# A change to a kernel

A Trainium2 kernel in raw Bass. Each change is traced through the code before it is run; then its result is given, and at the end why.

## The inputs

From the reference program:

~~~python
D_MODEL = 1024
BATCH = 1
SEQ = 512
DEPTH = 2
DEC_BATCH = 1
DEC_SEQ = 64
PAST_LEN = 1024
CHUNK = 64
HEAD_DIM = 64
A_HEADS = 4
A_WIDTH = A_HEADS * HEAD_DIM
A_BAND_CHUNKS = 8
A_WINDOW = A_BAND_CHUNKS * CHUNK
REL_MAX = 128
REL_SIZE = REL_MAX + CHUNK
B_HEADS = 8
B_WIDTH = B_HEADS * HEAD_DIM
Q_BLOCK = 128
C_GROUPS = 4
C_GROUP_W = 64
C_WIDTH = C_GROUPS * C_GROUP_W
C_CHUNK = 128
N_BRANCH = 3
P_TOTAL = 3 * A_WIDTH + 3 * B_WIDTH + B_HEADS + 2 * C_WIDTH + N_BRANCH * D_MODEL
D_FF = 2752
FFN_RES = 0.5
N_MOD = 9
RMS_EPS = 1e-6
NEG_INF = -1e30
FORGET_BIAS_INIT = 3.0
kernel_name = "hybrid_streaming_encoder_step"
_drawn_inputs = setup_inputs
def setup_inputs(seed: int = 0) -> dict:
    key = jax.random.key(seed)
    ks = jax.random.split(key, 26)
    def nrm(k, shape, s=1.0):
        return jax.random.normal(k, shape, jnp.float32) * s
    a_rows = min(A_WINDOW, PAST_LEN)
    return {
        "x_prompt": nrm(ks[0], (BATCH, SEQ, D_MODEL)),
        "x_sample": nrm(ks[1], (DEC_BATCH, DEC_SEQ, D_MODEL)),
        "c_prompt": nrm(ks[2], (BATCH, D_MODEL)),
        "c_sample": nrm(ks[3], (DEC_BATCH, D_MODEL)),
        "cache_a_k": nrm(ks[4], (DEPTH, DEC_BATCH, a_rows, A_HEADS, HEAD_DIM)),
        "cache_a_v": nrm(ks[5], (DEPTH, DEC_BATCH, a_rows, A_HEADS, HEAD_DIM)),
        "cache_b_k": nrm(ks[6], (DEPTH, DEC_BATCH, PAST_LEN, B_HEADS, HEAD_DIM)),
        "cache_b_v": nrm(ks[7], (DEPTH, DEC_BATCH, PAST_LEN, B_HEADS, HEAD_DIM)),
        "cache_b_logf": jax.nn.log_sigmoid(FORGET_BIAS_INIT + nrm(ks[8], (DEPTH, DEC_BATCH, PAST_LEN, B_HEADS))),
        "w_ada": nrm(ks[9], (DEPTH, D_MODEL, N_MOD * D_MODEL), 0.5 * D_MODEL ** -0.5),
        "b_ada": nrm(ks[10], (DEPTH, N_MOD * D_MODEL), 0.02),
        "norm_g": 1.0 + nrm(ks[11], (DEPTH, 6, D_MODEL), 0.01),
        "ffn_w1": nrm(ks[12], (DEPTH, 2, D_MODEL, 2 * D_FF), D_MODEL ** -0.5),
        "ffn_w2": nrm(ks[13], (DEPTH, 2, D_FF, D_MODEL), D_FF ** -0.5),
        "w_in": nrm(ks[14], (DEPTH, D_MODEL, P_TOTAL), D_MODEL ** -0.5),
        "b_forget": FORGET_BIAS_INIT + nrm(ks[15], (DEPTH, B_HEADS), 0.1),
        "b_gate": nrm(ks[16], (DEPTH, N_BRANCH * D_MODEL), 0.02),
        "a_rel_bias": nrm(ks[17], (DEPTH, A_HEADS, REL_SIZE), 0.5),
        "c_vnorm_g": 1.0 + nrm(ks[18], (DEPTH, C_WIDTH), 0.01),
        "c_spatial_w": nrm(ks[19], (DEPTH, C_GROUPS, C_CHUNK, C_CHUNK), C_CHUNK ** -0.5),
        "c_spatial_b": 1.0 + nrm(ks[20], (DEPTH, C_GROUPS, C_CHUNK), 0.1),
        "w_br_a": nrm(ks[21], (DEPTH, A_WIDTH, D_MODEL), A_WIDTH ** -0.5),
        "w_br_b": nrm(ks[22], (DEPTH, B_WIDTH, D_MODEL), B_WIDTH ** -0.5),
        "w_br_c": nrm(ks[23], (DEPTH, C_WIDTH, D_MODEL), C_WIDTH ** -0.5),
        "w_out": nrm(ks[24], (DEPTH, D_MODEL, D_MODEL), D_MODEL ** -0.5),
    }
def setup_inputs(seed=0):
    import zlib
    import numpy as np
    out = dict(_drawn_inputs(seed))
    spreads = {}
    factors = {'cache_b_logf': 46.388,
     'norm_g': 5.156,
     'b_gate': 8.0,
     'a_rel_bias': 3.011,
     'c_vnorm_g': 22.884,
     'cache_b_v': 3.444,
     'b_forget': 4.128}
    for name, (base, spread) in spreads.items():
        noise = np.random.default_rng([zlib.crc32(name.encode()), seed]).standard_normal(out[name].shape)
        drawn = base * np.exp(spread * noise) if base else spread * noise
        out[name] = jnp.asarray(drawn.astype(out[name].dtype))
    for name, factor in factors.items():
        out[name] = (out[name] * factor).astype(out[name].dtype)
    return out
~~~

## The kernel

This version passes the check below. Parts that the changes do not touch are left out, as marked.

~~~python
import itertools
import numpy as np
import concourse.bass as bass
from concourse import mybir
F32 = mybir.dt.float32
F32R = mybir.dt.float32r
ACT = mybir.ActivationFunctionType
ALU = mybir.AluOpType
AXX = mybir.AxisListType.X
P = 128
D_MODEL = 1024
SEQ = 512
DEC = 64
TOK = SEQ + DEC
HALF = TOK // 2
DEPTH = 2
PAST = 1024
A_WIN = 512
HD = 64
# ... lines 20 to 24 left out
KD = D_MODEL // P
KF = -(-D_FF // P)
N_MOD = 9
# ... lines 28 to 35 left out
TWINS = UNITS // 2
# ... lines 37 to 49 left out
ALIGN = 128
GAP = 512
TRI = 3 * KD
CHUNK_TILES = KD
CHUNK_COLS = CHUNK_TILES * P
# ... lines 55 to 61 stand in the diff
assert 2 * TAIL == P
CHUNKS = [("f1a", F1_CHUNKS), ("f2a", KF), ("tri", 3 * (NP + 1)), ("uc", 2), ("gate", 4 * KD), ("out", KD),
          ("f1b", F1_CHUNKS), ("f2b", KF)]
NORMED = 5
F1_GROUPS = KF - 2 - JOINS
TRI_PAIRS = [0, 1, 2] + [(g + T + 1) % 2 for T in range(1, NP + 1) for g in range(3)]
GROUPS = [("f1a", F1_GROUPS, F1_GROUPS), ("f2a", KD // 2, KD // 2), ("tri", TRI_PAIRS.count(0), TRI_PAIRS.count(1)), ("uc", 1, 1),
          ("gate", 3 * KD, 3 * KD), ("out", 4, 3), ("f1b", F1_GROUPS, F1_GROUPS), ("f2b", KD // 2, KD // 2)]
N_MODS = DEPTH * N_MOD
FIRST_MODS = (1, 0)
# ... lines 72 to 80 stand in the diff
    half, units, at = 0, [], {}
    for stage, first, second in ADA_STAGES:
        at[stage] = len(units)
        for part, mods in ((0, first), (1, second)) if first else ():
            half ^= part
            units += [(stage, half, m * KD + t) for m in mods for t in range(KD)]
    at[None] = len(units)
    return units, at
# ... lines 89 to 113 stand in the diff
    return {1: (1, 1), 2: (1, 2), 3: (1, 2), 5: (1, 1), 6: (1, 2), 7: (1, 2)}.get(m, (0, 0))
def running(counts):
    at, base = [0] * (len(counts[0]) - 1), {}
    for name, *n in counts:
        base[name] = tuple(at)
        at = [x + y for x, y in zip(at, n)]
# ... lines 120 to 123 left out
def chunk(l, ph, i):
    return l * CHUNK_N + CHUNK_AT[ph][0] + i
def raw_loads(c):
    i = c % CHUNK_N
    for at in (chunk(0, "f1a", f1_chunk(JOIN0)), chunk(0, "f1b", f1_chunk(JOIN0))):
        if at <= i < at + 4 * JOINS:
            return (1, 1, 2, int(i - at < 4 * JOINS - 4))[(i - at) % 4]
    return 1
# ... lines 132 to 137 stand in the diff
def chunk_cols(c):
    return GATE_COLS if c % CHUNK_N == chunk(0, "tri", GATE_AT) else CHUNK_COLS
def f2_tiles(o):
# ... lines 141 to 149 left out
BANDS_AT = 2
# ... lines 151 to 162 left out
H_GROUPS = ((0, 1), (1, 2), (2, 4), (4, 6), (6, 8))
# ... lines 164 to 188 left out
def is_last(l, j):
    return l == DEPTH - 1 and j == 2
# ... lines 191 to 194 left out
        self.sem = nc.alloc_semaphore(name)
        self.per_layer, self.slots, self.step = per_layer, slots, step
    def done(self, l, n):
        return (l * self.per_layer + n + 1) * self.step + self.slots
# ... lines 199 to 213 left out
    for at in (17, 21, 14, 5, 3, 2, 22, 18, 10, 7, 6):
# ... lines 215 to 219 left out
    done, end = STAGE_ENDS[st - 1] if st else LEAD, st * TRI + (part + 1) * KD
    for step, n in enumerate(stage_work(st)):
# ... lines 222 to 250 left out
def build_program(nc, ins, outs):
    arena = [(nc.sbuf_base + 31) // 32 * 32]
    def sb(name, shape, dt=F32, at=None):
        n = int(np.prod(shape[1:])) * 4
        if at is None and n >= ALIGN * SLOTS:
            arena[0] = (arena[0] + ALIGN - 1) // ALIGN * ALIGN
        if at is None:
            at = arena[0]
            arena[0] += (n + 31) // 32 * 32
# ... lines 260 to 265 stand in the diff
    w_lo = sb("w_lo", [P, SLOTS, CHUNK_COLS], F32R)
    w_in = sb("w_raw", [P, SLOTS, CHUNK_COLS], at=w_at)
# ... lines 268 to 273 stand in the diff
    const = sb("const", [P, NCONST, P])
    x_at = arena[0]
# ... lines 276 to 278 left out
    arena[0] = xl_at + KD * XW * 4
# ... lines 280 to 295 left out
    big = arena[0] + (ALIGN - arena[0]) % (2 * ALIGN)
    hid_hi = sb("hid_hi", [P, KF, TOK], F32R, at=big)
    hid_lo = sb("hid_lo", [P, KF - 1, TOK], F32R, at=big + KF * TOK * 4)
    sil = sb("sil", [P, KF, TOK], at=big)
# ... lines 300 to 309 stand in the diff
    start_bands = sb("start_bands", [P, TOK], at=big + 5 * TOK * 4)
    first_at = big + 7 * TOK * 4
    ada_first = sb("ada_first", [P, 4, KD, ADA_K], at=first_at)
# ... lines 313 to 327 left out
    at = [att]
# ... lines 329 to 362 left out
    ps = nc.alloc_psum_tensor("ps", [P, 8, 512], F32)
    pair = [ps[:, 2 * p:2 * p + 2, 0:HALF] for p in range(4)]
# ... lines 365 to 371 stand in the diff
    score = [ps[:, 4, :], ps[:, 5, :]]
    turned = ps[:, 6, :]
    f_sum = ps[:, 4, P:2 * P]
    def sample_score(e):
        return score[e] if e < 2 else turned
# ... lines 377 to 382 stand in the diff
    f_sample = nc.dram_tensor("f_sample", (DEPTH, B_HEADS, DEC), F32, kind="Internal").ap()
    def two(ap):
# ... lines 385 to 387 left out
    S = lambda *a, **k: Signal(nc, *a, **k)
    raw_full = [S(f"raw_full{s}", 0, step=16) for s in range(SLOTS)]
    hi_ready = S("hi_ready", 0)
    lo_ready = S("lo_ready", 0)
    chunk_done = S("chunk_done", 0)
# ... lines 393 to 399 stand in the diff
    c_rows_out = S("c_rows_out", 0, step=16)
    c_half_in = S("c_half_in", 0, step=16)
# ... lines 402 to 412 left out
    part_taken = S("part_taken", 2 * JOINS)
    joined = S("joined", 2 * JOINS * 7)
    sil_half = S("sil_half", 2 * JOINS)
    hid_joined = S("hid_joined", 2 * JOINS)
    t_sum = S("t_sum", 2 * 4)
    t_high = S("t_high", 2 * 4)
# ... lines 419 to 443 left out
    h_ready = S("h_ready", 6 * len(H_GROUPS))
# ... lines 445 to 510 left out
    def h_index(j, b, k):
        return (j * 2 + b) * len(H_GROUPS) + next(i for i, (k0, k1) in enumerate(H_GROUPS) if k0 <= k < k1)
    def shifts(l, n):
        at = (l * N_MOD + 3 * n) * KD
        return ada_all[:, at:at + KD, :]
    def following(l, j):
        return (l, j + 1) if j < 2 else (l + 1, 0)
# ... lines 518 to 523 left out
    def _(sp):
# ... lines 525 to 534 left out
        def row_of(name, index):
            return ins[name][index:index + 1, :, :].rearrange("a p n -> (a p) n")
        def mixer_inputs(l):
            sp.wait_ge(ada_used.sem, ada_used.done(0, ADA_ENDS[l, "f2a"] - 1))
# ... lines 539 to 548 left out
        def load(l, ph, i, src, index):
            c = chunk(l, ph, i)
            if c >= SLOTS:
                sp.wait_ge(chunk_done.sem, chunk_done.done(0, c - SLOTS))
# ... lines 553 to 555 left out
        def load_joined(l, ab, i):
# ... lines 557 to 564 left out
            for v, parts in enumerate(loads):
                slot = (c + v) % SLOTS
                sp.wait_ge(chunk_done.sem, chunk_done.done(0, c + v - SLOTS))
                spare_read(l, ab, c + v)
                if parts is None:
                    sp.dma_start(w_in[:, slot, :].rearrange("p (a n) -> p a n", a=2),
                                 ins["f1"][at:at + 2, :, 0:n].rearrange("a p n -> p a n")
                                 ).then_inc(raw_full[slot].sem, 16)
                else:
                    for to, src in parts:
                        sp.dma_start(w_in[:, slot, to:to + n], src).then_inc(raw_full[slot].sem, 16)
        def spare_read(l, ab, c):
            i, v = divmod(c - SLOTS - chunk(l, "f1" + ab, f1_chunk(JOIN0)) - 3, 4)
            if v == 0 and 0 <= i < JOINS - 1:
                sp.wait_ge(w_sum.sem, w_sum.done(l, 4 * (joined_index(ab, JOIN0) + i + 1) + 2))
        def load_f1(l, ab, i):
# ... lines 581 to 584 left out
                return
            else:
                halves = (0, 1)
# ... lines 588 to 593 stand in the diff
            sp.dma_start(tail_ug[TAIL:P, :], tail_gu[0:TAIL, :]).then_inc(tail_in.sem, 16)
        first_ada(*FIRST_PARTS[0])
        for l in range(DEPTH):
# ... lines 597 to 605 left out
            for name, out in (("cache_a_k", "roll_k"), ("cache_a_v", "roll_v")):
                sp.dma_start(outs[out][l:l + 1, :, :], ins[name][l:l + 1, DEC:A_WIN, :]).then_inc(roll_out.sem, 16)
            for i in range(KF):
# ... lines 609 to 614 stand in the diff
                    mixer_inputs(l)
            for i in (0, 1):
                load(l, "uc", i, ins["uc"], l * 2 + i)
# ... lines 618 to 621 left out
            for i in range(KF):
                load_f1(l, "b", i)
            for i in range(KF):
# ... lines 625 to 630 stand in the diff
                sp.dma_start(outs["h"][:, k0:k1, columns(b)], h[:, k0:k1, columns(b)]).then_inc(out_h.sem, 16)
    @block.tensor
    def _(pe):
        credits(pe, [prob_turned, o_summed])
        mm, turn_in = nc.tensor.matmul, nc.tensor.transpose
        def split_tile(out, c, t, hi, lo, cols, first, last, halves=BOTH):
# ... lines 637 to 655 left out
        def whole_chunk(l, ph, i, p, group, hi, lo, cols, gate=None):
# ... lines 657 to 663 left out
            r.then_inc(chunk_done.sem, 1)
        def chunk_pair(l, ph, i, pairs, cols, ab):
# ... lines 666 to 668 left out
            for k in range(KD):
                for s in (0, 1):
                    r = split_tile(pairs[s], c + s, k, x_hi[:, k, :], x_lo[:, k, :], cols, k == 0, k == KD - 1)
                    if k == KD - 1:
                        r.then_inc(chunk_done.sem, 1)
                if k < KD - 1:
                    r.then_inc(x_read.sem, 1)
        def joined_pair(l, ab, i):
            ph, n = "f1" + ab, joined_index(ab, i)
            c = chunk(l, ph, f1_chunk(i))
            def part(j, v, half, hi, lo):
                slot, bank = (c + v) % SLOTS, join_bank(i, j)
                for k in range(half_k):
                    at = (half * half_k + k) * P
                    wh, wl = w_hi[:, slot, at:at + P], w_lo[:, slot, at:at + P]
                    for m, (w, moved) in enumerate(((wh, hi(k)), (wh, lo(k)), (wl, hi(k)))):
                        r = mm(ps[:, bank, 0:HALF], w, moved, start=k == 0 and m == 0,
                               stop=k == half_k - 1 and m == 2)
                return r
# ... lines 688 to 694 stand in the diff
            if i == JOIN0:
                pe.wait_ge(hid_ready.sem, hid_ready.done(l, (ab == "b") * (NORMED + 1) + NORMED - 1))
            else:
                pe.wait_ge(joined.sem, joined.done(l, 7 * (n - 1) + 4))
# ... lines 699 to 701 left out
            part(1, 0, 1, *t_block(2)).then_inc(chunk_done.sem, 1)
# ... lines 703 to 706 left out
            part(3, 1, 1, *t_block(3)).then_inc(chunk_done.sem, 1)
# ... lines 708 to 712 left out
            part(5, 2, 1, *x_block(half_k, 0)).then_inc(chunk_done.sem, 1)
            chunk_ready(c + 3)
            if i == JOIN0:
# ... lines 716 to 721 stand in the diff
        def sum_of_y(l, j, b):
            pe.wait_ge(y_added.sem, y_added.done(l, last_piece(j, b)))
# ... lines 724 to 744 left out
        def x_tiles(l, ph, n, b, group, ks):
            for k in ks:
                pe.wait_ge(x_ready.sem, x_ready.done(l, x_index(n, b, k)))
                for s in group:
                    r = x_half(l, ph, s, k, b)
                    if b and k == KD - 1:
                        r.then_inc(chunk_done.sem, 1)
# ... lines 752 to 801 left out
        def first_ada(i):
            m, half = FIRST_PARTS[i]
# ... lines 804 to 813 left out
        def ffn(l, ab, n):
# ... lines 815 to 819 left out
            whole_chunk(l, ph, 3, 1, 1, x_hi, x_lo, moving,
                        gate=(lambda t: t == BANDS_AT and sum_of_h(*((l, n - 1) if n else (l - 1, 2))))
# ... lines 822 to 830 left out
            for i in range(NORMED, KF):
                if JOIN0 <= i < JOIN1:
                    joined_pair(l, ab, i)
                    continue
                if i == JOIN1:
# ... lines 836 to 841 stand in the diff
            at = 0 if ab == "a" else KF + KD
            for o in range(KD - 1):
                p, group = y_pair(n, o)
                pair_free(l, ph, p, group)
                for t in f2_tiles(o):
# ... lines 847 to 856 left out
                    if t % CHUNK_TILES == CHUNK_TILES - 1:
                        r.then_inc(chunk_done.sem, 1)
# ... lines 859 to 863 left out
            for b in BOTH:
                for t in f2_tiles(o):
# ... lines 866 to 877 left out
                    if b and t % CHUNK_TILES == CHUNK_TILES - 1:
                        r.then_inc(chunk_done.sem, 1)
            if is_last(l, n):
                last_sum_of_y(l, n)
        def out_products(l):
            for i in range(KD - 3):
                whole_chunk(l, "out", i, *y_pair(1, i), m_hi, m_lo, split_columns,
                            gate=(lambda t: pe.wait_ge(prod_lo.sem, prod_lo.done(l, KF + t))) if i == 0 else None)
# ... lines 886 to 948 left out
        def before_pairs(l):
# ... lines 950 to 981 left out
            for T in (0, 1):
                for n, hh in itertools.product(range(4), (0, 1)):
                    g, rows = 2 * T + hh, slice(HD * hh, HD * hh + HD)
                    mm(ps[rows, 5 + T, n * P:(n + 1) * P], v_tok_c[:, n, g * HD:(g + 1) * HD], w_mix[:, g, :],
                       start=True, stop=True)
                for hh in (0, 1):
                    g, rows = 2 * T + hh, slice(HD * hh, HD * hh + HD)
# ... lines 989 to 992 left out
        def stage(l, st, cached, seg0, work):
            base = st * UNITS
            def scores(pair_no, e=0):
                _, i, m, _, _, segs = unit_shape(2 * pair_no, cached)
# ... lines 997 to 1005 left out
                for hh in (0, 1):
                    rows = slice(hh * HD, hh * HD + HD)
# ... lines 1008 to 1015 left out
            def turn(u):
                hh, i, m, nk, nb, _ = unit_shape(u, cached)
# ... lines 1018 to 1037 left out
            def weigh(pair_no):
                n, u = st * TWINS + pair_no, 2 * pair_no
                _, i, m, nk, nb, _ = unit_shape(u, cached)
# ... lines 1041 to 1045 left out
                for b in range(nb):
                    w = min(P, nk - b * P)
                    for hh in (0, 1):
                        cols = slice(hh * HD, hh * HD + HD)
# ... lines 1050 to 1111 left out
        def merge(l):
            for m in range(KD):
# ... lines 1114 to 1124 left out
                for t0, t1, p, group in ((0, 2, 1, 1), (2, 6, 0, 2), (6, 8, 1, 2)):
# ... lines 1126 to 1128 left out
                    r.then_inc(branch_done.sem if t1 < KD else chunk_done.sem, 1)
# ... lines 1130 to 1147 left out
    def _(act):
        credits(act, [prob_t_ready, acc_free[0]])
        A, copy = nc.scalar.activation, nc.scalar.copy
        begun = [0]
        def split_hi():
# ... lines 1153 to 1161 left out
            copy(w_hi[:, c % SLOTS, :], w_in[:, c % SLOTS, :]).then_inc(hi_ready.sem, 1)
        def high_of_joined(l, ab, i, v):
            c = begun[0]
            assert c == chunk(l, "f1" + ab, f1_chunk(i) + v)
            begun[0] += 1
            act.wait_ge(w_sum.sem, w_sum.done(l, 4 * joined_index(ab, i) + (0, 1, 3, 2)[v]))
            n = CHUNK_COLS if v < 3 else CHUNK_COLS // 2
# ... lines 1169 to 1175 stand in the diff
        def joined_parts(l, ab, i):
            ph, n = "f1" + ab, joined_index(ab, i)
            act.wait_ge(half_done.sem, half_done.done(l, 3 * n))
            copy(sil[:, i, columns(0)], ps[:, join_bank(i, 0), 0:HALF]).then_inc(part_taken.sem, 1)
            if i > JOIN0:
                high_of_joined(l, ab, i, 2)
            if i == JOIN0:
                act.wait_ge(acc_free[1].sem, acc_free[1].done(l, GROUP_AT[ph][1] + f1_group(1, i - 1)))
                copy(hid_hi[:, i - 1, :], hid[:, i - 1, :]).then_inc(prod_hi.sem, 1)
# ... lines 1185 to 1192 left out
            act.wait_ge(joined.sem, joined.done(l, 7 * n + 6))
# ... lines 1194 to 1196 left out
        def chunk_over(l, ph, i):
            act.wait_ge(chunk_done.sem, chunk_done.done(0, chunk(l, ph, i)))
        def ffn_up(l, ab):
            ph, at = "f1" + ab, (0 if ab == "a" else KF + KD)
            mine, first = (0, 0) if ab == "a" else (NORMED + 1, 3)
# ... lines 1202 to 1211 left out
            for i in range(NORMED):
                if i == 1 and not l and ab == "a":
                    split_hi()
                if i < 2:
                    act.wait_ge(g_scaled.sem, g_scaled.done(l, first + i))
                elif i < NORMED - 1:
                    act.wait_ge(acc_free[0].sem, acc_free[0].done(l, GROUP_AT[ph][0] + f1_group(0, i)))
                else:
# ... lines 1220 to 1223 left out
                    act.wait_ge(g_scaled.sem, g_scaled.done(l, first + 2))
# ... lines 1225 to 1227 left out
                act.wait_ge(hid_ready.sem, hid_ready.done(l, mine + i))
                copy(hid_hi[:, i, :], hid[:, i, :]).then_inc(prod_hi.sem, 1)
# ... lines 1230 to 1234 left out
                elif i == 2:
                    split_hi()
                    for k in range(KD // 2, KD):
# ... lines 1238 to 1243 stand in the diff
                if JOIN0 <= i < JOIN1:
                    joined_parts(l, ab, i)
# ... lines 1246 to 1255 left out
                act.wait_ge(chunk_done.sem, chunk_done.done(0, chunk(l, ph, f1_chunk(i))))
# ... lines 1257 to 1263 left out
                copy(hid_hi[:, i, :], hid[:, i, :]).then_inc(prod_hi.sem, 1)
# ... lines 1265 to 1268 left out
            act.wait_ge(hid_ready.sem, hid_ready.done(l, mine + NORMED))
            copy(hid_hi[:, KF - 1, :], tail_hid[:, :]).then_inc(prod_hi.sem, 1)
# ... lines 1271 to 1369 left out
        def ffn_down(l, ab, j):
# ... lines 1371 to 1380 left out
            def half(b, o):
# ... lines 1382 to 1389 left out
        def out_down(l):
# ... lines 1391 to 1393 left out
            def half(b, i):
# ... lines 1395 to 1464 left out
        def stage(l, st, cached, seg0, o_tile, last):
# ... lines 1466 to 1470 left out
            def expo(u):
                hh, i, m, nk, nb, _ = unit_shape(u, cached)
# ... lines 1473 to 1476 left out
            def take_turned(u):
                hh, i, m, nk, nb, _ = unit_shape(u, cached)
# ... lines 1479 to 1499 left out
            def take_o(pair_no):
                _, i, m, _, _, _ = unit_shape(2 * pair_no, cached)
# ... lines 1502 to 1551 left out
        for half in (0, 1):
# ... lines 1553 to 1581 left out
    def _(dve):
        credits(dve, [acc_free[1], y_added, scores_taken, o_taken])
        V = nc.vector
        begun = [0]
        def split_lo():
# ... lines 1587 to 1600 left out
            V.tensor_tensor(w_lo[:, s, :], w_in[:, s, :], w_hi[:, s, :], ALU.subtract).then_inc(lo_ready.sem, 1)
        def low_of_joined(l, ab, i, v):
# ... lines 1603 to 1606 left out
            dve.wait_ge(w_sum.sem, w_sum.done(l, 4 * joined_index(ab, i) + (1, 3, 3, 3)[v]))
            dve.wait_ge(hi_ready.sem, hi_ready.done(0, c))
            V.tensor_tensor(w_lo[:, s, 0:n], w_in[:, s, 0:n], w_hi[:, s, 0:n], ALU.subtract).then_inc(lo_ready.sem, 1)
        def low_of_t(l, ab, order):
# ... lines 1611 to 1617 stand in the diff
            c = chunk(l, ph, f1_chunk(i))
            s1, u2 = sil[:, i, columns(0)], sil[:, i, columns(1)]
            c21, u3 = hid[:, i, columns(0)], hid[:, i, columns(1)]
            if part == 0:
                dve.wait_ge(part_taken.sem, part_taken.done(l, n))
                dve.wait_ge(half_done.sem, half_done.done(l, 3 * n + 1))
                out, base, j = u2, s1, 2
            elif part == 1:
                dve.wait_ge(chunk_done.sem, chunk_done.done(0, c))
                dve.wait_ge(joined.sem, joined.done(l, 7 * n))
                out, base, j = u3, u2, 1
            elif part == 2:
                dve.wait_ge(chunk_done.sem, chunk_done.done(0, c + 1))
                dve.wait_ge(joined.sem, joined.done(l, 7 * n + 1))
# ... lines 1632 to 1635 left out
            elif part == 4:
                dve.wait_ge(joined.sem, joined.done(l, 7 * n + 2))
                out, base, j = u3, u3, 4
            elif part == 5:
                dve.wait_ge(chunk_done.sem, chunk_done.done(0, c + 2))
                out, base, j = s1, s1, 5
            else:
                dve.wait_ge(chunk_done.sem, chunk_done.done(0, c + 3))
                dve.wait_ge(joined.sem, joined.done(l, 7 * n + 3))
                out, base, j = u2, u2, 6
            V.tensor_tensor(out, base, ps[:, join_bank(i, j), 0:HALF], ALU.add if part else ALU.subtract
                            ).then_inc(joined.sem, 1)
        def product_of_joined(l, ab, i):
            n = joined_index(ab, i)
            dve.wait_ge(sil_half.sem, sil_half.done(l, n))
            dve.wait_ge(joined.sem, joined.done(l, 7 * n + 4))
            V.scalar_tensor_tensor(out=hid[:, i, :], in0=hid[:, i, :], scalar=-1.0, in1=sil[:, i, :],
                                   op0=ALU.mult, op1=ALU.mult).then_inc(hid_joined.sem, 1)
        def low_of_hid(l, ab, i):
            dve.wait_ge(prod_hi.sem, prod_hi.done(l, (0 if ab == "a" else KF + KD) + i))
            V.tensor_tensor(hid_lo[:, i, :], hid[:, i, :], hid_hi[:, i, :], ALU.subtract).then_inc(prod_lo.sem, 1)
# ... lines 1657 to 1683 left out
        def ada(l, ph, n):
            for u in range(modulated[0], min(modulated[0] + n, ADA_ENDS[l, ph])):
# ... lines 1686 to 1696 stand in the diff
        def modulated_all(l, ph):
            assert modulated[0] == ADA_ENDS[l, ph], (l, ph, modulated[0])
        def ffn_up(l, ab):
            ph, at = "f1" + ab, (0 if ab == "a" else KF + KD)
            mine, first = (0, 0) if ab == "a" else (NORMED + 1, 3)
            if l or ab == "b":
                norm_of_h(*((l, 1) if ab == "b" else (l - 1, 2)))
            for i in range(NORMED):
                if i == 0:
# ... lines 1706 to 1712 left out
                    dve.wait_ge(chunk_done.sem, chunk_done.done(0, chunk(l, ph, 3)))
# ... lines 1714 to 1717 left out
                elif i < NORMED - 1:
                    if i == 3:
                        dve.wait_ge(chunk_done.sem, chunk_done.done(0, chunk(l, ph, 6)))
# ... lines 1721 to 1724 left out
                    dve.wait_ge(chunk_done.sem, chunk_done.done(0, chunk(l, ph, 2 * i + 1)))
# ... lines 1726 to 1728 left out
                else:
# ... lines 1730 to 1733 left out
                    dve.wait_ge(chunk_done.sem, chunk_done.done(0, chunk(l, ph, 2 * i + 1)))
# ... lines 1735 to 1737 left out
                dve.wait_ge(sil_ready.sem, sil_ready.done(l, mine + i))
# ... lines 1739 to 1743 left out
                if i == 1:
                    dve.wait_ge(chunk_done.sem, chunk_done.done(0, chunk(l, ph, 4)))
# ... lines 1746 to 1752 left out
            for i in range(NORMED, KF - 1):
# ... lines 1754 to 1756 left out
                if i == NORMED:
# ... lines 1758 to 1761 left out
                    low_of_t(l, ab, 3)
                    low_of_joined(l, ab, JOIN0, 1)
# ... lines 1764 to 1770 stand in the diff
                if i == JOIN0 - 1:
                    low_of_joined(l, ab, JOIN0, 3)
                else:
# ... lines 1774 to 1780 stand in the diff
            dve.drain()
            dve.sem_inc(tail_made.sem, 1)
            split_lo()
            modulated_all(l, ph)
            dve.wait_ge(sil_ready.sem, sil_ready.done(l, mine + NORMED))
# ... lines 1786 to 1788 left out
            V.tensor_tensor(upper, tail_hid[TAIL:P, :], upper, ALU.subtract).then_inc(prod_lo.sem, 1)
# ... lines 1790 to 1812 left out
        def low_shift(l, n, index):
            dve.wait_ge(shift_high.sem, index)
# ... lines 1815 to 1826 stand in the diff
            if not is_last(l, j):
                low_shift(*following(l, j), shift_high.done(l, j))
# ... lines 1829 to 1835 left out
        def norm_of_y(l, j, b, step):
            cols, n = columns(b), (2 * j + b) * 3 + step
# ... lines 1838 to 1855 left out
        def scale_z(l, j, b, i):
            k0, k1 = H_GROUPS[i]
            r1 = rms[:, R1:R1 + 1, columns(b)].to_broadcast((P, k1 - k0, HALF))
            if i == 0:
                dve.wait_ge(y_norm_step.sem, y_norm_step.done(l, (2 * j + b) * 3 + 2))
# ... lines 1861 to 1866 stand in the diff
        def x_low(l, n, b, k):
            dve.wait_ge(x_high.sem, x_high.done(l, x_index(n, b, k)))
            for _, g, part in spans((b,)):
# ... lines 1870 to 1981 left out
        def ada_add(i):
            m, half = FIRST_PARTS[i]
            dve.wait_ge(ada_turned.sem, ada_turned.done(0, i))
            k0 = m * KD + half * KD // 2
            mine = ada_all[:, k0:k0 + KD // 2, :]
# ... lines 1987 to 1998 left out
        def fold_pre(l, n):
            for g in (0, 1):
                V.scalar_tensor_tensor(out=pre_scale[:, n, :, g], in0=modulation(l, 3 * n + 1, g), scalar=1.0,
                                       in1=norm_g[:, l, 2 * n, :], op0=ALU.add, op1=ALU.mult)
            dve.drain()
# ... lines 2004 to 2153 left out
        def stage(l, st, cached, seg0, o_tile, last):
# ... lines 2155 to 2214 left out
            def take_o(pair_no):
                _, i, m, _, _, _ = unit_shape(2 * pair_no, cached)
                n, cols = st * TWINS + pair_no, slice(i * P, i * P + m)
# ... lines 2218 to 2268 left out
                    dve.wait_ge(chunk_done.sem, chunk_done.done(0, chunk(l, "gate", 4 * m + br)))
# ... lines 2270 to 2286 left out
                dve.wait_ge(chunk_done.sem, chunk_done.done(0, chunk(l, "gate", 4 * m + 3)))
# ... lines 2288 to 2351 left out
    def _(pool):
        pool.sem_inc(kv_free.sem, kv_free.slots)
        def dma(dst, src, signal):
            nc.gpsimd.dma_start(dst, src).then_inc(signal.sem, 16)
        def row_of(name, index):
            return ins[name][index:index + 1, :, :].rearrange("a p n -> (a p) n")
# ... lines 2358 to 2363 left out
        def sum_of_w(l, ab, i, order):
# ... lines 2365 to 2374 left out
            elif order == 2:
                pool.wait_ge(w_sum.sem, w_sum.done(l, at + 1))
                pool.wait_ge(chunk_done.sem, chunk_done.done(0, c + 3 - SLOTS))
# ... lines 2378 to 2384 left out
        def t_sums(l, ab):
            n = (ab == "b") * 4
            pool.wait_ge(x_full_made.sem, x_full_made.done(l, (ab == "b") * KD + KD - 1))
            x00, x01 = x_full[:, 0:half_k, columns(0)], x_full[:, 0:half_k, columns(1)]
# ... lines 2389 to 2399 stand in the diff
            t_sums(l, ab)
            for i in range(JOIN0, JOIN1):
# ... lines 2402 to 2404 left out
        def ada_loads(l, ph, begin=0, end=None):
            first, last = ADA_AT[l, ph], ADA_ENDS[l, ph]
            for u in range(first + begin, last if end is None else first + end):
                _, half, n = ADA_UNITS[u]
                cols = slice(half * ADA_K, (half + 1) * ADA_K)
                if c_changes(u):
# ... lines 2411 to 2419 stand in the diff
            dma(cache_v[:, 0:n // P, :].rearrange("p t n -> p (t n)"), row_of("cv_" + ab, index), cv_in)
        def strip_rows(l, a):
            dma(strip[:, :, :].rearrange("p a n -> p (a n)"), row_of("strip", l * A_PAIRS + a), strip_in)
# ... lines 2423 to 2425 left out
        def sample_decay_rows(l, b):
            for hh in (0, 1):
                rows, g = slice(hh * HD, hh * HD + HD), b * 2 + hh
# ... lines 2429 to 2446 left out
        def stage(l, st, k_tile, v_tile, after):
# ... lines 2448 to 2497 left out
def tiles(w, k_tiles, chunks):
    n, rows, cols = w.shape
# ... lines 2500 to 2502 left out
def layout(v):
# ... lines 2504 to 2511 left out
    ada = f["w_ada"].reshape(DEPTH, KD, P, N_MOD, D_MODEL).transpose(0, 3, 1, 2, 4)
    first = ada.reshape(N_MODS * KD, P, D_MODEL)[0:RING_FROM].reshape(2, KD, P, 2, ADA_K)
# ... lines 2514 to 2521 left out
    g["f1"] = tiles(w1, KD, 1)
# ... lines 2523 to 2534 left out
    for first, heads in ((3 * A_HEADS * HD, B_HEADS), (0, A_HEADS)):
# ... lines 2536 to 2545 left out
    g["gate"] = tiles(np.concatenate([gl, br], 2).transpose(0, 1, 3, 2, 4).reshape(DEPTH, D_MODEL, -1), KD, 1)
# ... lines 2547 to 2563 left out
    for ab, heads, n in (("a", A_HEADS, A_WIN), ("b", B_HEADS, PAST)):
# ... lines 2565 to 2571 left out
def kernel(**inputs):
# ... lines 2573 to 2576 left out
    ins = {k: nc.dram_tensor(f"in_{k}", a.shape, mybir.dt.from_np(a.dtype), kind="ExternalInput").ap()
# ... lines 2578 to 2588 left out
    def sample(t, heads, before=None):
# ... lines 2590 to 2599 left out
~~~

## The check

Each version is built for the chip and then run in the instruction-level simulator with its race detector on. The run must end, and the outputs must be finite and agree with the reference within bounds. A version can fail by a data race, a semaphore race, a deadlock, NaN or inf, wrong values, a read of memory that it has not written, or a refusal by the build. The simulator fills memory that was never written with NaN and refuses most reads of bytes that still belong to an earlier tile. The race detector takes semaphore waits and drains, with what follows from them, as order. Queue order serves between TensorE's matmuls and transposes, except in the row-tile case below; on another engine it does not order a compute instruction's write after an earlier compute instruction's read, whatever the distance. It also counts as data races, when nothing orders them, two engines on one PSUM bank and 32-partition quadrant, reads included; two matmuls from different row tiles of one tiling mode into one bank and quadrant; and two Pool instructions in which different Q7 cores both read or both write the same 16 partitions, the cores being counted from each operand's start partition. A wait on an engine's compute instruction covers its earlier compute instructions. Most reads of SBUF or PSUM bytes last written under another tensor's name are refused, padding included.

## Change 1, to the kernel above

~~~diff
--- before.py
+++ after.py
@@ -55,7 +55,7 @@
 GATE_AT, GATE_COLS = 3, KD * P // 4
 SLOTS = 5
 F1_LOADS = 2 * KF - 1
-JOIN0, JOIN1 = 6, 13
+JOIN0, JOIN1 = 6, 17
 JOINS = JOIN1 - JOIN0
 F1_CHUNKS = F1_LOADS + 2 * JOINS
 TAIL = D_FF - (KF - 1) * P
@@ -72,9 +72,9 @@
 RING_FROM = 2 * KD
 FIRST_PARTS = [(m, half) for m in FIRST_MODS for half in (0, 1)]
 ADA_K = D_MODEL // 2
-ADA_STAGES = [((0, "f1a"), (2, 4), (2, 4)), ((0, "f2a"), (3, 5, 7), (3, 5)), ((0, "gate"), (6, 7), (6,)),
-              ((0, "f1b"), (8, 10), (8, 10)), ((0, "f2b"), (9, 11), (9, 11)), ((1, "f1a"), (12, 13), (12, 13)),
-              ((1, "f2a"), (14, 16), (14, 16)), ((1, "gate"), (15,), (15,)), ((1, "f1b"), (17,), (17,)),
+ADA_STAGES = [((0, "f1a"), (2,), (2,)), ((0, "f2a"), (4, 3, 5, 7), (4, 3, 5)), ((0, "gate"), (7, 6), (6,)),
+              ((0, "f1b"), (8,), (8,)), ((0, "f2b"), (9, 10, 12, 13), (9, 10, 12)), ((1, "f1a"), (11,), (11,)),
+              ((1, "f2a"), (14, 15), (13, 14, 15)), ((1, "gate"), (16,), (16,)), ((1, "f1b"), (17,), (17,)),
               ((1, "f2b"), (), ())]
 AFTER_PAIRS = ((0, "gate"), (1, "gate"))
 def ada_units():
@@ -89,25 +89,30 @@
 ADA_UNITS, ADA_AT = ada_units()
 ADA_ENDS = {stage: min(a for a in ADA_AT.values() if a > ADA_AT[stage]) if mods else ADA_AT[stage]
             for stage, mods, _ in ADA_STAGES}
+def ada_slots(u):
+    return 2 if ADA_UNITS[u][0][1] == "gate" else 4
+ADA_SLOT = [(u - ADA_AT[stage]) % ada_slots(u) for u, (stage, _, _) in enumerate(ADA_UNITS)]
+ADA_TURN = [ADA_SLOT[:u].count(slot) for u, slot in enumerate(ADA_SLOT)]
+def ada_before(u):
+    return max((v for v in range(u) if ADA_SLOT[v] == ADA_SLOT[u]), default=None)
 def c_loads(u):
     return sum(c_changes(v) for v in range(u + 1))
 def c_changes(u):
     stage, half, _ = ADA_UNITS[u]
     return u == 0 or half != ADA_UNITS[u - 1][1] or (u == ADA_AT[stage] and stage in AFTER_PAIRS)
 SHIFT_AT = {0: 6, 1: 1, 2: 6}
-def f1_units(l, ab, i):
-    if (l, ab) == (1, "b"):
-        return 2 if i >= JOIN1 else 0
-    return {13: 5, 14: 5, 15: 6, 17: 4, 18: 4, 19: 4, 20: 4}.get(i, 0)
+def f1_units(i):
+    return {17: 5, 18: 3, 19: 4, 20: 4}.get(i, 0)
 def f1_group(p, i):
     return i - 2 + p - (JOINS if i >= JOIN1 else 0) if i >= NORMED else max(0, i - 1) if p == 0 else i
 def f1_chunk(i):
     return 2 * i + 2 * min(max(0, i - JOIN0), JOINS)
 def f2_units(l, ab):
-    if (l, ab) == (0, "a"):
-        return iter([2, 3] * 4 + [2, 2, 0] + [2] * 8 + [0] * KF)
-    half = {(0, "a"): 8, (0, "b"): 8, (1, "a"): 8, (1, "b"): 0}[l, ab]
-    return iter([2] * half + [0] + [2] * half + [0] * KF)
+    if (l, ab) == (1, "b"):
+        return iter([0] * KF)
+    if l:
+        return iter([2] * 8 + [0] + [3, 2, 3, 2, 3, 2, 3, 3, 3] + [0] * KF)
+    return iter([3, 3, 3, 4, 3, 3, 3, 3, 4, 3] + [0] + [3] * 8 + [0] * KF)
 def gate_units(l, m):
     if l == 0:
         return {1: (2, 2), 2: (2, 2), 3: (2, 2), 4: (2, 2), 6: (2, 2), 7: (2, 2)}.get(m, (0, 0))
@@ -132,6 +137,8 @@
 def raw_landed(c):
     return 16 * sum(raw_loads(k) for k in range(c % SLOTS, c + 1, SLOTS))
 def join_bank(i, j):
+    if i == JOIN1 - 1 and j == 6:
+        j = 0
     return (7 * (i - JOIN0) + j + 4) % 8
 def joined_index(ab, i):
     return (ab == "b") * JOINS + i - JOIN0
@@ -260,6 +267,7 @@
         assert at + n <= nc.sbuf_usable_end, (name, at + n, nc.sbuf_usable_end)
         return nc.alloc_sbuf_tensor_at(name, shape, dt, offset=at)
     h = sb("h", [P, KD, TOK])
+    h_at = arena[0] - KD * TOK * 4
     w_hi = sb("w_hi", [P, SLOTS, CHUNK_COLS], F32R)
     w_at = arena[0]
     w_gate = sb("w_gate", [P, SLOTS, CHUNK_COLS], at=w_at - SLOTS * CHUNK_COLS * 4)
@@ -268,6 +276,8 @@
     ada_at = arena[0]
     c_half = sb("c_half", [P, 2, ADA_K])
     ada_w = sb("ada_w", [P, 2, ADA_K])
+    ada_slot = [ada_w[:, s, :] for s in (0, 1)] + \
+        [sb(f"ada_more{k}", [P, ADA_K], at=h_at + k * TOK * 4)[:, :] for k in (KD - 2, KD - 1)]
     mask = sb("mask", [P, NMASK, P], at=ada_at)
     c_bias = sb("c_bias", [P, 2, P], at=ada_at + NMASK * P * 4)
     fx = sb("fx", [P, 6, NT, B_HEADS], at=ada_at + (NMASK + 2) * P * 4)
@@ -300,10 +310,10 @@
     hid = sb("hid", [P, KF - 1, TOK], at=big + KF * TOK * 4)
     x_full = sb("x_full", [P, KD, TOK], at=big + 6 * TOK * 4)
     half_k = KD // 2
-    t_hi = sb("t_hi", [P, 4, half_k, HALF], F32R, at=big + 14 * TOK * 4)
-    t_at = big + (KF + JOIN1) * TOK * 4
-    t_raw = sb("t_raw", [P, 4, half_k, HALF], at=t_at)
-    t_lo = sb("t_lo", [P, 4, half_k, HALF], F32R, at=t_at)
+    t_hi = sb("t_hi", [P, 4, half_k, HALF], F32R, at=h_at)
+    t_at = [big + (rows + JOIN1) * TOK * 4 + n * half_k * HALF * 4 for rows in (KF, 0) for n in (0, 1)]
+    t_raw = [sb(f"t_raw{t}", [P, half_k, HALF], at=t_at[t]) for t in range(4)]
+    t_lo = [sb(f"t_lo{t}", [P, half_k, HALF], F32R, at=t_at[t]) for t in range(4)]
     rms = sb("rms", [P, 3, TOK], at=big + 2 * TOK * 4)
     sq_h = sb("sq_h", [P, KD, TOK], at=big + 5 * TOK * 4)
     sq_in = sb("sq_in", [P, KD, XW], at=xl_at)
@@ -365,7 +375,8 @@
     sum_y = [ps[:, bank, 0:HALF] for bank in (4, 7)]
     def shifted(p):
         return ps[:, 2 * p + 1, HALF:HALF + SH]
-    ada_out = [ps[:, bank, 0:ADA_K] for bank in (5, 6)]
+    ada_out = [ps[:, bank, 0:ADA_K] for bank in (5, 6)] + \
+        [sb(f"ada_out{k}", [P, ADA_K], at=h_at + k * TOK * 4)[:, :] for k in (KD - 4, KD - 3)]
     start_ps = ps[:, 5:7, 0:HALF]
     first_ps = [ps[:, 7, i * P:(i + 1) * P] for i in range(4)]
     first_turn = [ps[:, 1, i * P:(i + 1) * P] for i in range(4)]
@@ -377,6 +388,7 @@
     att_out = ps[:, 7, 0:P]
     turned_more = ps[0:DEC, 7, 256:256 + P]
     v_more = ps[0:DEC, 7, 384:384 + P]
+    h_scratch = nc.dram_tensor("h_scratch", (P, KD, TOK), F32, kind="Internal").ap()
     c_scratch = nc.dram_tensor("c_scratch", (2, D_MODEL), F32, kind="Internal").ap()
     f_prompt = nc.dram_tensor("f_prompt", (DEPTH, B_HEADS, SEQ), F32, kind="Internal").ap()
     f_cached = nc.dram_tensor("f_cached", (DEPTH, B_HEADS, PAST), F32, kind="Internal").ap()
@@ -393,7 +405,9 @@
     acc_free = [S(f"acc_free{s}", GROUP_N[s], 1) for s in (0, 1)]
     first_full = [S(f"first_full{s}", 0, step=16) for s in range(4)]
     first_used = S("first_used", 0)
-    ada_full = [S(f"ada_full{s}", 0, step=16) for s in (0, 1)]
+    ada_full = [S(f"ada_full{s}", 0, step=16) for s in range(4)]
+    h_spilled = S("h_spilled", 8, step=16)
+    h_back = S("h_back", 8, step=16)
     ada_used = S("ada_used", 0)
     c_rows_in = S("c_rows_in", 0, step=16)
     c_rows_made = S("c_rows_made", 0)
@@ -588,6 +602,27 @@
             for u in halves:
                 spare_read(l, ab, chunk(l, "f1" + ab, f1_chunk(i) + u))
                 load(l, "f1" + ab, f1_chunk(i) + u, ins["f1"], (2 * l + (ab == "b")) * F1_LOADS + 2 * i + u)
+            if i in (3, 4) and (l or ab == "b"):
+                for k in range(4 * (i - 3), 4 * (i - 2), 2):
+                    spill_h(l, ab, k)
+            elif i == JOIN1 + 2:
+                sp.wait_ge(chunk_done.sem, chunk_done.done(0, chunk(l, "f1" + ab, f1_chunk(JOIN1) - 1)))
+                for k in range(0, KD - 4, 2):
+                    reload_h(l, ab, k)
+        def spill_h(l, ab, k):
+            before = (l, 1) if ab == "b" else (l - 1, 2)
+            sp.wait_ge(h_ready.sem, h_ready.done(before[0], h_index(before[1], 1, k + 1)))
+            sp.dma_start(h_scratch[:, k:k + 2, :], h[:, k:k + 2, :]).then_inc(h_spilled.sem, 16)
+        def reload_h(l, ab, k):
+            if l or ab == "b":
+                sp.wait_ge(h_spilled.sem, h_spilled.done(l, (ab == "b") * 4 - 1))
+                sp.dma_start(h[:, k:k + 2, :], h_scratch[:, k:k + 2, :]).then_inc(h_back.sem, 16)
+            else:
+                sp.dma_start(h[:, k:k + 2, :], ins["x"][:, k:k + 2, :]).then_inc(h_back.sem, 16)
+        def last_of_h(l, ab):
+            sp.wait_ge(ada_used.sem, ada_used.done(0, ADA_ENDS[l, "f2" + ab] - 1))
+            reload_h(l, ab, KD - 4)
+            reload_h(l, ab, KD - 2)
         def exchange_tail(l, f):
             sp.wait_ge(tail_made.sem, tail_made.done(l, f))
             sp.dma_start(tail_ug[0:TAIL, :], tail_gu[TAIL:P, :]).then_inc(tail_in.sem, 16)
@@ -609,6 +644,7 @@
                 load(l, "f2a", i, ins["f2"], l * 2 * KF + i)
                 if i == TAIL_AT:
                     exchange_tail(l, 0)
+            last_of_h(l, "a")
             for i in range(3 * (NP + 1)):
                 load(l, "tri", i, ins["tri"], l * 3 * (NP + 1) + i)
                 if i == MIX_AT:
@@ -625,6 +661,7 @@
                 load(l, "f2b", i, ins["f2"], l * 2 * KF + KF + i)
                 if i == TAIL_AT:
                     exchange_tail(l, 1)
+            last_of_h(l, "b")
         for b in BOTH:
             for k0, k1 in OUT_H:
                 sp.wait_ge(h_ready.sem, h_ready.done(DEPTH - 1, h_index(2, b, k1 - 1)))
@@ -688,7 +725,7 @@
             def x_block(k0, b):
                 return (lambda k: x_hi[:, k0 + k, split_columns(b)]), (lambda k: x_lo[:, k0 + k, split_columns(b)])
             def t_block(t):
-                return (lambda k: t_hi[:, t, k, :]), (lambda k: t_lo[:, t, k, :])
+                return (lambda k: t_hi[:, t, k, :]), (lambda k: t_lo[t][:, k, :])
             def t_wait(order):
                 if i == JOIN0:
                     pe.wait_ge(t_ready.sem, t_ready.done(l, (ab == "b") * 4 + order))
@@ -716,6 +753,9 @@
                 pair_free(l, ph, 1, f1_group(1, JOIN1))
             else:
                 pe.wait_ge(joined.sem, joined.done(l, 7 * (n - 1) + 5))
+            if i == JOIN1 - 1:
+                pe.wait_ge(part_taken.sem, part_taken.done(l, n))
+                pe.wait_ge(joined.sem, joined.done(l, 7 * n))
             part(6, 3, 0, *x_block(half_k, 1)).then_inc(chunk_done.sem, 1)
         def x_half(l, ph, s, k, b):
             return split_tile(s, chunk(l, ph, s), k, x_hi[:, k, :], x_lo[:, k, :], moving, k == 0, k == KD - 1, (b,))
@@ -836,6 +876,8 @@
                     pe.wait_ge(joined.sem, joined.done(l, 7 * joined_index(ab, JOIN1 - 1) + 5))
                 whole_chunk(l, ph, f1_chunk(i), 0, f1_group(0, i), x_hi, x_lo, split_columns,
                             gate=x_is_full if i == NORMED else None)
+                if i == JOIN1:
+                    pe.wait_ge(joined.sem, joined.done(l, 7 * joined_index(ab, JOIN1 - 1) + 6))
                 if i < KF - 1:
                     whole_chunk(l, ph, f1_chunk(i) + 1, 1, f1_group(1, i), x_hi, x_lo, split_columns)
             ph = "f2" + ab
@@ -1169,7 +1211,7 @@
             copy(w_hi[:, c % SLOTS, 0:n], w_in[:, c % SLOTS, 0:n]).then_inc(hi_ready.sem, 1)
         def high_of_t(l, ab, t, order):
             act.wait_ge(t_sum.sem, t_sum.done(l, (ab == "b") * 4 + (0, 2, 1, 3)[t]))
-            copy(t_hi[:, t, :, :], t_raw[:, t, :, :]).then_inc(t_high.sem, 1)
+            copy(t_hi[:, t, :, :], t_raw[t][:, :, :]).then_inc(t_high.sem, 1)
         def high_of_hid(l, ab, i):
             act.wait_ge(hid_joined.sem, hid_joined.done(l, joined_index(ab, i)))
             copy(hid_hi[:, i, :], hid[:, i, :]).then_inc(prod_hi.sem, 1)
@@ -1238,6 +1280,8 @@
                         full_of_h(l, ab, k)
                 elif i == 3:
                     split_hi()
+                    if l or ab == "b":
+                        act.wait_ge(h_spilled.sem, h_spilled.done(l, (ab == "b") * 4 - 1))
                     high_of_t(l, ab, 2, 0)
                     high_of_t(l, ab, 1, 1)
             for i in range(NORMED, KF - 1):
@@ -1611,7 +1655,7 @@
             n, t = (ab == "b") * 4, (2, 1, 3, 0)[order]
             dve.wait_ge(t_sum.sem, t_sum.done(l, n + 3))
             dve.wait_ge(t_high.sem, t_high.done(l, n + order))
-            V.tensor_tensor(t_lo[:, t, :, :], t_raw[:, t, :, :], t_hi[:, t, :, :], ALU.subtract
+            V.tensor_tensor(t_lo[t][:, :, :], t_raw[t][:, :, :], t_hi[:, t, :, :], ALU.subtract
                             ).then_inc(t_ready.sem, 1)
         def join_parts(l, ab, i, part):
             ph, n = "f1" + ab, joined_index(ab, i)
@@ -1686,11 +1730,12 @@
                 at = ADA_UNITS[u][2]
                 if c_changes(u):
                     dve.wait_ge(c_half_in.sem, c_half_in.done(0, c_loads(u) - 1))
-                dve.wait_ge(ada_full[u % 2].sem, ada_full[u % 2].done(0, u // 2))
+                mine = ada_slot[ADA_SLOT[u]]
+                dve.wait_ge(ada_full[ADA_SLOT[u]].sem, ada_full[ADA_SLOT[u]].done(0, ADA_TURN[u]))
                 for g in (0, 1):
                     so_far = ada_all[:, at, g:g + 1]
-                    out = ada_w[:, u % 2, :] if g else ada_out[u % 2]
-                    r = V.tensor_tensor_reduce(out, ada_w[:, u % 2, :], c_half[:, g, :], 1.0, so_far,
+                    out = mine if g else ada_out[ADA_SLOT[u]]
+                    r = V.tensor_tensor_reduce(out, mine, c_half[:, g, :], 1.0, so_far,
                                                ALU.mult, ALU.add, so_far)
                 r.then_inc(ada_used.sem, 1)
                 modulated[0] += 1
@@ -1764,7 +1809,7 @@
                     low_of_joined(l, ab, JOIN0, 2)
                 else:
                     split_lo()
-                    ada(l, ph, f1_units(l, ab, i) // 2)
+                    ada(l, ph, f1_units(i) // 2)
                 dve.wait_ge(chunk_done.sem, chunk_done.done(0, chunk(l, ph, f1_chunk(i) + 1)))
                 dve.wait_ge(acc_free[0].sem, acc_free[0].done(l, GROUP_AT[ph][0] + f1_group(0, i)))
                 V.tensor_tensor(two(hid[:, i, :]), pair[1], two(sil[:, i, :]), ALU.mult).then_inc(acc_free[1].sem, 1)
@@ -1774,7 +1819,7 @@
                     split_lo()
                 low_of_hid(l, ab, i)
                 if i >= JOIN1:
-                    ada(l, ph, f1_units(l, ab, i) - f1_units(l, ab, i) // 2)
+                    ada(l, ph, f1_units(i) - f1_units(i) // 2)
             i = KF - 1
             dve.wait_ge(chunk_done.sem, chunk_done.done(0, chunk(l, ph, f1_chunk(i))))
             V.tensor_copy(two(tail_gu[:, :]), pair[0]).then_inc(acc_free[0].sem, 1)
@@ -1815,12 +1860,11 @@
             V.tensor_tensor(x_lo[:, :, SHIFT_COLS], shifts(l, n), x_hi[:, :, SHIFT_COLS], ALU.subtract)
         def full_tiles(l, j, begin):
             fold_post(l, j)
-            if not is_last(l, j):
-                fold_pre(*following(l, j))
             dve.sem_inc(post_ready.sem, 1)
             for p in pieces(j):
                 begin(p)
                 if p == SHIFT_AT[j] and not is_last(l, j):
+                    fold_pre(*following(l, j))
                     dve.drain()
                     dve.sem_inc(shift_made.sem, 1)
                 add_y(l, j, p)
@@ -1861,6 +1905,8 @@
             V.tensor_tensor(z[:, k0:k1, split_columns(b)], z[:, k0:k1, split_columns(b)], r1, ALU.mult).then_inc(z_scaled.sem, 1)
         def new_h(l, j, b, i):
             k0, k1 = H_GROUPS[i]
+            if j != 1:
+                dve.wait_ge(h_back.sem, h_back.done(l, (j == 2) * 4 + 3))
             dve.wait_ge(z_scaled.sem, z_scaled.done(l, h_index(j, b, k0)))
             V.tensor_tensor(h[:, k0:k1, columns(b)], h[:, k0:k1, columns(b)], z[:, k0:k1, split_columns(b)], ALU.add
                             ).then_inc(h_ready.sem, 1)
@@ -2389,11 +2435,11 @@
             x10, x11 = x_full[:, half_k:KD, columns(0)], x_full[:, half_k:KD, columns(1)]
             if (l, ab) == (0, "a"):
                 pool.wait_ge(c_rows_out.sem, c_rows_out.done(0, 0))
-            nc.gpsimd.tensor_tensor(t_raw[:, 0, :, :], x00, x01, ALU.subtract).then_inc(t_sum.sem, 1)
-            nc.gpsimd.tensor_tensor(t_raw[:, 2, :, :], x11, x01, ALU.subtract).then_inc(t_sum.sem, 1)
+            nc.gpsimd.tensor_tensor(t_raw[0][:, :, :], x00, x01, ALU.subtract).then_inc(t_sum.sem, 1)
+            nc.gpsimd.tensor_tensor(t_raw[2][:, :, :], x11, x01, ALU.subtract).then_inc(t_sum.sem, 1)
             for t, before, x, op, order in ((1, 0, x11, ALU.add, 0), (3, 1, x10, ALU.subtract, 2)):
                 pool.wait_ge(t_sum.sem, t_sum.done(l, n + order))
-                nc.gpsimd.tensor_tensor(t_raw[:, t, :, :], t_raw[:, before, :, :], x, op).then_inc(t_sum.sem, 1)
+                nc.gpsimd.tensor_tensor(t_raw[t][:, :, :], t_raw[before][:, :, :], x, op).then_inc(t_sum.sem, 1)
         def sums_and_loads(l, ab):
             ph = "f1" + ab
             ada_loads(l, ph, 0, 2)
@@ -2411,9 +2457,11 @@
                     if u:
                         pool.wait_ge(ada_used.sem, ada_used.done(0, u - 1))
                     dma(c_half[:, :, :], c_scratch[:, cols].partition_broadcast(P), c_half_in)
-                if u > 1:
-                    pool.wait_ge(ada_used.sem, ada_used.done(0, u - 2))
-                dma(ada_w[:, u % 2, :], row_of("ada", n - RING_FROM)[:, cols], ada_full[u % 2])
+                if ada_before(u) is not None:
+                    pool.wait_ge(ada_used.sem, ada_used.done(0, ada_before(u)))
+                if ph in ("f1a", "f1b") and u - first in (2, 3):
+                    pool.wait_ge(chunk_done.sem, chunk_done.done(0, chunk(l, ph, f1_chunk(JOIN1) - 1)))
+                dma(ada_slot[ADA_SLOT[u]], row_of("ada", n - RING_FROM)[:, cols], ada_full[ADA_SLOT[u]])
         def caches(l, ab, index):
             n = PAST if ab == "b" else A_WIN
             dma(cache_k[:, 0:n], row_of("ck_" + ab, index), ck_in)
~~~

### Trace

1. The hunks in order.
- JOIN1 13→17, so JOINS is 11; chunk, group and signal counts scale.
- ADA_STAGES is redistributed; `ADA_SLOT`, `ADA_TURN`, `ada_before` give four slots outside the gate and two inside; the f1 and f2 unit tables change.
- `join_bank` moves part 6 of the last joined pair.
- `ada_more6/7` and `ada_out4/5` go in h rows 6, 7 and 4, 5. `t_hi` moves onto all of h; `t_raw`/`t_lo` split into four tensors.
- `h_scratch`, `h_spilled`, `h_back`, and spill/reload DMAs on SP; ACT waits on the spill, `new_h` on the reload.
- PE waits near JOIN1; `fold_pre` moves to piece SHIFT_AT; Pool's ada loads change their waits.

2. Counts. KF = 22, so F1_CHUNKS = 43+22 = 65 and F1_GROUPS = 9. `f1_group(0,21)` = 21-2-11 = 8, the last of nine. `f1_group(1,17)` = 5, the number the old JOIN1 gave. `f1_chunk(16)` = 52, so the last joined pair has chunks 52..55 and i=17 starts at 56. Consistent.

3. Is each modulation half computed once? `half ^= part` flips at each second part. Stage f1a(0): half 0 of 2, half 1 of 2. f2a(0): half 1 of 4,3,5,7, then half 0 of 4,3,5. gate(0): half 0 of 7,6, half 1 of 6. f1b(0): both halves of 8. f2b(0): half 0 of 9,10,12,13, half 1 of 9,10,12. f1a(1): 11. f2a(1): half 0 of 14,15, half 1 of 13,14,15. gate(1): 16; f1b(1): 17. Every half of 2..17 appears once.
Unit sums: f1 5+3+4+4 = 16 in every f1 stage. f2 layer 0 is 32+24 = 56 in both stages; f2a(1) is 16+24 = 40; gates 24 and 16. All match `modulated_all`.

4. Is `fold_pre` early for its data? For (0,"f2a") mods 4 and 3 in half 0 are the 16 units after the `0` entry; six entries of 3 cover them, so 17 entries must be consumed by `begin(6)`. Tile 6 ends at tile-row 7·22/8 = 19.25, so 20 chunks must be split before PE finishes it. How entries map to chunks is in left-out lines; with one entry per split and a small lead, 17 is reached. (1,"f2a") needs only 3+2+3 = 8 units for mod 13. At j = 1 mods 6,7 or 15,16 have been finished by the end of the gate stage. No printed line contradicts it.

5. Does `post_ready` lose the drain that `fold_pre` gave? With `is_last(l, j)` the passing code already ran `fold_post` and then `sem_inc` directly, so that sequence was sufficient without `fold_pre`. The moved `fold_pre` is followed by `dve.drain()` before `shift_made`, and h_ready increments come later still on DVE. Closed.

6. Last joined pair's banks. i=16: (74+j)%8 gives 2,3,4,5,6,7 for j=0..5; j=6 would be 0 and now is 2. The matmul into bank 2 must follow ACT's copy of j=0: `pe.wait_ge(part_taken.sem, part_taken.done(l, n))` holds that. Part 0 reads j=2, so its wait adds only order, and it depends on half_done 3n+1, which part 6 does not produce.
i=17's pair 0 uses banks 0,1, last used by i=15 (j=5,6), covered by the wait on 7n+5 of i=16. Pair 1 uses banks 2,3, now behind `joined` 7n+6, the last part. No conflict.
Ada scratch banks 5,6 were parts 3,4 of i=16, already joined by DVE before its i=17 work.

7. Sizes and placement of t. One row is 576·4 = 2304 bytes; h is 18432 bytes, and t_hi is 4·4·288·4 = 18432: exact fit. `h_at` subtracts the same 18432, a multiple of 32. Each t_raw is 4608 bytes, two rows: rows 39-40, 41-42, 17-18, 19-20 of big. The hid_lo area ends at row 43. x_full is rows 6..13, rms 2..4, sq_h 5..12: disjoint.
`ada_first` spans rows 7 to 35.4; rows 17..20 belong to its part 1, the second half of mod 0. That part feeds the shift for upper x, and Pool waits for x_full KD-1 before writing, so PE's reads are past.
ACT writes sil row 17 only after chunk 56, by which time PE has read t_lo[2]. DVE's hid row 17 also waits for a chunk of i=17. t_lo overwrites t_raw after t_sum n+3 and t_high, so Pool's and ACT's reads are ordered.

8. May ACT overwrite h with t_hi? ACT's own `make_x` reads of h come earlier on its queue, which does not by itself order a later write. The route is x_full_made → Pool → t_sum → `act.wait_ge(t_sum.sem...)`, which covers them. DVE's x_low reads precede the chunks and g_scaled values already waited on.
For the spill, counts are: (0,b) done(0,3) = 64 after 4 DMAs; (1,a) done(1,-1) = 128 after 8; (1,b) done(1,3) = 192 after 12. Each wait is for everything issued, so partial DMA increments cannot mislead it; the Trainium skill's DMA page warns that only the full count means landed.
Spill reads wait h_ready of the second half at k+1, and every earlier group increments first.

9. Reload. At i=19 SP waits for chunk 55, after PE's last t_hi read, then loads rows 0..3. Rows 4..7 wait for the last ada_used of the f2 stage. h_back counts: (0,0) 64, (0,2) 128, (1,0) 192, (1,2) 256, four DMAs each. `new_h` waits these for j=0,2; for j=1 h is intact. Bytes 4..7 are thus last written under the name h when read. In (1,"f2b") no units exist and ADA_ENDS-1 is the last unit of f1b, already done.
Scratch reuse: a later spill follows h_ready, which follows h_back. Layer 0 restores from ins["x"], whose slicing mirrors outs["h"]; the original load is left out.

10. Ada slots in h. Units 2,3 of an f1 stage are the first into rows 6,7; Pool waits chunk 55 there. DVE's discarded g=0 output goes to rows 4,5 only after ada_full of slot 2 or 3, so it inherits that order. Gate uses slots 0,1 only, so h stays safe in the mixer. `ADA_TURN` counts loads per slot; each reload of a slot waits for its previous user. ada_slot rows need 2048 of 2304 bytes. Two SBUF inputs start at partition 0: legal.

11. Deadlock? Pool's chunk-55 wait would stall only if later weight sums stood behind it. The old unit 2 waited for a unit used from JOIN1 on, so it already followed the joins. SP in `last_of_h` holds back tri loads until f2's ada ends; DVE consumes that in at most 19 entries against 22 f2 chunks. The entry-to-chunk lead is left out, yet 19 also was the old maximum. SP's spill waits at i=3 depend on the previous phase, already loaded.

12. No fault is found. The riskiest access is t_hi and ada rows over h, closed by the ACT wait on h_spilled and the `new_h` wait on h_back. Residual doubt lies in the unseen f2 loop (steps 4 and 11), with wrong values or a hang as its possible outcome. The forecast is a pass.

Verdict before the run: it passes the check (chance of passing: 75 in 100).

### Result

The version passed the check. It also gave the right result on a Trainium2 chip.

## Why change 1 passed

A near version failed with a data race:

~~~text
PsumBankConflict: PSUM bank conflict (core 0): DVE READ(ps) and the earlier PE WRITE(ps) both use PSUM bank 0, partitions 0-31, and nothing orders them: the earlier instruction is PE instruction #1653 and engine DVE is only synchronized with PE instructions through #1650.
Prior Instruction I-3064 :  PE Matmult out=[dt.float32@ps_set:[[4096, 128], [1, 288]]] in=[dt.float32r@x_lo_63_set:[[5120, 128], [1, 288]], dt.float32r@w_hi_50_set+1024:[[5120, 128], [1, 128]]] start_tensor_calc=False stop_tensor_calc=False tile_size=(128, 128) tile_position=(0, 0) 
[cut]
~~~

From that version to this one (the hunks that bear on the fault; 4 others are left out):

~~~diff
--- before.py
+++ after.py
@@ -138,4 +138,6 @@
     return 16 * sum(raw_loads(k) for k in range(c % SLOTS, c + 1, SLOTS))
 def join_bank(i, j):
+    if i == JOIN1 - 1 and j == 6:
+        j = 0
     return (7 * (i - JOIN0) + j + 4) % 8
 def joined_index(ab, i):
@@ -750,4 +754,7 @@
             else:
                 pe.wait_ge(joined.sem, joined.done(l, 7 * (n - 1) + 5))
+            if i == JOIN1 - 1:
+                pe.wait_ge(part_taken.sem, part_taken.done(l, n))
+                pe.wait_ge(joined.sem, joined.done(l, 7 * n))
             part(6, 3, 0, *x_block(half_k, 1)).then_inc(chunk_done.sem, 1)
         def x_half(l, ph, s, k, b):
@@ -870,4 +877,6 @@
                 whole_chunk(l, ph, f1_chunk(i), 0, f1_group(0, i), x_hi, x_lo, split_columns,
                             gate=x_is_full if i == NORMED else None)
+                if i == JOIN1:
+                    pe.wait_ge(joined.sem, joined.done(l, 7 * joined_index(ab, JOIN1 - 1) + 6))
                 if i < KF - 1:
                     whole_chunk(l, ph, f1_chunk(i) + 1, 1, f1_group(1, i), x_hi, x_lo, split_columns)
~~~

The easiest place to break is the last joined pair, i = 16. Without the added branch, `(7 * (i - JOIN0) + j + 4) % 8` puts its part 6 in bank 80 % 8 = 0. The chunk of i = 17 then opens in pair 0, banks 0 and 1, after a wait on `joined` only up to 7n+5. DVE's read of part 6 counts as 7n+6, so nothing ordered it against that write.

The near version's message fits: bank 0, DVE read, PE write. The stationary operand `w_hi_50_set+1024` is slot 1, and chunk 56 % 5 = 1, so PE #1653 is likely i = 17's first tile. DVE's wait on chunk 55 likely reaches only #1650. The bank-conflict rule comes from the check and the message; the Trainium skill's PSUM page gives the same hazard.

Here `j = 0` moves part 6 to bank 2. PE first waits for `part_taken`, ACT's copy of part 0, and pair 1 (banks 2 and 3) waits for `joined` 7n+6. Banks 0 and 1 then last held parts 5 and 6 of i = 15, which the 7n+5 wait covers. In the kernel before the change, i = 12 put part 6 in bank 52 % 8 = 4, outside both pairs.

The trace in hindsight. One sentence of step 9 is too broad: "Layer 0 restores from ins["x"]" holds only for (0, "a"), since `if l or ab == "b"` makes (0, "b") reload from `h_scratch`. The conclusion of step 9 stands. Step 6 decided it: it computed bank 0 for part 6 without the branch and closed bank 2 with `part_taken` and pair 1 with `joined` 7n+6; the near version's run shows that this was a real risk, which step 12 does not name. Steps 4 and 11 rested on left-out lines: how f2 entries map to chunks, and the lead between split and use. The pass settles for the simulator that 17 entries arrive before piece 6 and that `last_of_h` causes no hang. The correct run on the chip is a separate result, for that run. Step 9 left the original load of h unseen; the right values settle that `ins["x"]` restores it for (0, "a").

To carry over. When a rotation of PSUM banks is lengthened, recompute the banks of its last turn and compare each with the banks the next phase opens, counting whether the hand-over wait includes the last reader.
